# A change to a kernel

A Trainium2 kernel in raw Bass. Each change is traced through the code before it is run; then its result is given, and at the end why.

## The inputs

From the reference program:

~~~python
D_MODEL = 1024
BATCH = 1
SEQ = 256
DEPTH = 2
DEC_BATCH = 8
DEC_SEQ = 4
PAST_LEN = 2048
PAGE_SIZE = 128
N_BRANCH = 4
BRANCH_WIDTH = D_MODEL // N_BRANCH
EPS = 1e-6
GLA_HEADS = 4
GLA_HEAD_K = BRANCH_WIDTH // GLA_HEADS // 2
GLA_HEAD_V = BRANCH_WIDTH // GLA_HEADS
GLA_GATE_RANK = 16
GLA_GATE_TAU = 16.0
GLA_CHUNK = 32
MLA_HEADS = 4
MLA_NOPE_DIM = 64
MLA_ROPE_DIM = 32
MLA_V_DIM = BRANCH_WIDTH // MLA_HEADS
MLA_Q_LORA = 256
MLA_KV_LORA = 128
ROPE_THETA = 10000.0
Q_BLOCK = 128
RWKV_HEADS = 4
RWKV_HEAD = BRANCH_WIDTH // RWKV_HEADS
RWKV_DECAY_LORA = 64
RWKV_A_LORA = 64
RWKV_GATE_LORA = 128
RWKV_LN_EPS = 64e-5
MLSTM_HEADS = 4
MLSTM_HEAD_QK = BRANCH_WIDTH // MLSTM_HEADS
MLSTM_HEAD_V = BRANCH_WIDTH // MLSTM_HEADS
MLSTM_CHUNK = 64
MEM_LEN = 256
CA_HEADS = 4
CA_HEAD_DIM = D_MODEL // CA_HEADS
D_FF = 2816
CONV_W = 3
GLA_SIZES = (GLA_HEADS * GLA_HEAD_K, GLA_HEADS * GLA_HEAD_K, GLA_HEADS * GLA_HEAD_V, GLA_GATE_RANK, GLA_HEADS * GLA_HEAD_V)
~~~

The reference program's inputs, by name, type and shape:

~~~text
x_prompt: float32 [1, 256, 1024]
x_sample: float32 [8, 4, 1024]
mem_prompt: float32 [1, 256, 1024]
cache_ckv: float32 [2, 160, 128, 128]
cache_kpe: float32 [2, 160, 128, 32]
page_table: int32 [8, 16]
cache_mem_k: float32 [2, 8, 256, 4, 256]
cache_mem_v: float32 [2, 8, 256, 4, 256]
state_gla: float32 [2, 8, 4, 32, 64]
state_rwkv: float32 [2, 8, 4, 64, 64]
state_rwkv_shift: float32 [2, 8, 1024]
state_mlstm_c: float32 [2, 8, 4, 64, 64]
state_mlstm_n: float32 [2, 8, 4, 64]
state_mlstm_m: float32 [2, 8, 4]
state_conv: float32 [2, 8, 2, 2816]
norm_pre_mix: float32 [2, 1024]
norm_post_mix: float32 [2, 1024]
norm_pre_ca: float32 [2, 1024]
norm_post_ca: float32 [2, 1024]
norm_pre_ffn: float32 [2, 1024]
norm_post_ffn: float32 [2, 1024]
w_in: float32 [2, 1024, 7352]
gla_w_gate2: float32 [2, 16, 128]
gla_b_gate: float32 [2, 128]
gla_norm: float32 [2, 64]
mla_norm_q: float32 [2, 256]
mla_norm_kv: float32 [2, 128]
mla_w_uq: float32 [2, 256, 384]
mla_w_uk: float32 [2, 4, 128, 64]
mla_w_uv: float32 [2, 4, 128, 64]
rwkv_mu: float32 [2, 1024]
rwkv_w0: float32 [2, 256]
rwkv_w2: float32 [2, 64, 256]
rwkv_a0: float32 [2, 256]
rwkv_a2: float32 [2, 64, 256]
rwkv_g2: float32 [2, 128, 256]
rwkv_k_k: float32 [2, 256]
rwkv_k_a: float32 [2, 256]
rwkv_r_k: float32 [2, 4, 64]
rwkv_ln_w: float32 [2, 256]
rwkv_ln_b: float32 [2, 256]
mlstm_i_bias: float32 [2, 4]
mlstm_f_bias: float32 [2, 4]
mlstm_norm: float32 [2, 256]
w_branch: float32 [2, 4, 256, 1024]
w_out: float32 [2, 1024, 1024]
ca_norm_mem: float32 [2, 1024]
ca_w_q: float32 [2, 1024, 1024]
ca_w_k: float32 [2, 1024, 1024]
ca_w_v: float32 [2, 1024, 1024]
ca_w_o: float32 [2, 1024, 1024]
ffn_w_up: float32 [2, 1024, 5632]
ffn_conv_w: float32 [2, 3, 2816]
ffn_conv_b: float32 [2, 2816]
ffn_w_down: float32 [2, 2816, 1024]
~~~

## The kernel

This version passes the check below. Parts that the changes do not touch are left out, as marked.

~~~python
from contextlib import ExitStack
import numpy as np
import concourse.bass as bass
from concourse import mybir
F32 = mybir.dt.float32
I32 = mybir.dt.int32
ALU = mybir.AluOpType
ACT = mybir.ActivationFunctionType
AX = mybir.AxisListType
P = 128
D = 1024
KD = D // P
L = 2
TP, NB, TS = 256, 8, 4
NS = NB * TS
N = TP + NS
PAGES, PAGE = 16, 128
KV_SLOTS = 5
# ... lines 19 to 23 left out
CH = 64
NCH = TP // CH
TT = [(0, 128), (128, 128), (256, NS)]
# ... lines 27 to 44 left out
for _name, _n in (("gate2", 128), ("uq", 2 * 512), ("uk", 2 * 128), ("uv", 4 * 64), ("wa", 256), ("g2", 256)):
    MAT[_name] = _v
    _v += _n
NMAT = _v
# ... lines 49 to 55 stand in the diff
NCON = _v
SLOT = 16
RING = 5
ROW = 160
# ... lines 60 to 64 left out
def plan():
    tiles, at = [], 0
    def add(stage, index, n, reader, hold=False):
        nonlocal at
        tiles.append((stage, index, at, n, reader))
        if not hold:
            at += n
    for j in range(NF):
        add("in", j, KD, "act")
    at += (-at) % SLOT
    for i in range(3):
        add("in_tok", i, 4 * KD, "act", hold=i < 2)
    for stage, d, n in MIXING:
        add(stage, (d, n), *((KD, "act") if stage == "gate" else (2, "dve")))
    for j in range(KD):
        add("mem_k", j, KD, "act")
    for stage in ("mem_v0", "out", "mem_v1", "ca_q", "ca_o"):
        if stage in ("mem_v0", "mem_v1"):
            add(stage, 0, 4 * KD, "act", hold=True)
# ... lines 84 to 131 left out
PLACE = {stage: k * TIMES[series] for series, stages in STAGES.items() for k, stage in enumerate(stages)}
def program(nc, t_in, t_out):
    with ExitStack() as ctx:
# ... lines 135 to 137 left out
        def S(name):
            name = SERIES.get(name, name)
            if name not in sems:
                sems[name] = ctx.enter_context(nc.semaphore(name))
            return sems[name]
        def at(name, n=1):
            return S(name), n + PLACE.get(name, 0)
# ... lines 145 to 148 left out
        pages = sb("pages", [1, NB * PAGES], I32)
        X = sb("x_residual", [P, KD, N])
        H = sb("h_normed", [P, KD, N])
        O = sb("o_branches", [P, KD, N])
        SQ = sb("squares", [P, KD, N])
        PR = sb("projected", [P, RW, N])
        RE = sb("rwkv_projected", [P, 8, EXT])
# ... lines 156 to 162 stand in the diff
        def carve(word, *shape):
            n = int(np.prod(shape))
            assert word + n <= WORK, (word, n)
            a = work[:, word:word + n]
            if len(shape) == 2:
                a = a.rearrange("p (a b) -> p a b", a=shape[0])
            elif len(shape) == 3:
                a = a.rearrange("p (a b c) -> p a b c", a=shape[0], b=shape[1])
            return a, word + n
        def C(name, n=None, rows=P, r0=0):
            n = {"ident": P, "ones": P}.get(name, 1) if n is None else n
            return con[r0:r0 + rows, CON[name]:CON[name] + n]
# ... lines 175 to 178 left out
        ident = C("ident")
        eps, eps_r, one = C("eps"), C("eps_r"), C("one")
        kv, w0 = [], 0
        for i in range(KV_SLOTS - 1):
            a, w0 = carve(w0, PAGES, ROW)
            kv.append(a)
        lent = ring[:, LENT % RING:LENT % RING + 2, :].rearrange("p a b -> p (a b)")
        kv.append(lent[:, 0:PAGES * ROW].rearrange("p (g r) -> p g r", g=PAGES))
        g0 = w0
        g_t1, w0 = carve(g0, N)
        g_t2, w0 = carve(w0, N)
        g_t3, w0 = carve(w0, N)
        g_cum, w0 = carve(w0, N)
        g_eb, w0 = carve(w0, N)
        g_enb, w0 = carve(w0, N)
        g_ebe, w0 = carve(w0, N)
        g_q, w0 = carve(w0, N)
        g_k, w0 = carve(w0, N)
        g_ke, w0 = carve(w0, N)
        g_ktok, w0 = carve(w0, 3, P)
        g_att, w0 = carve(w0, 3, 512)
        sqf = SQ[:, :, :].rearrange("p a b -> p (a b)")
        g_vb = sqf[:, 0:4 * NB * 64].rearrange("p (h n) -> p h n", h=4)
        g_st, w0 = carve(w0, NCH + 1, 64)
        g_ra, w0 = carve(w0, 2, N)
        g_s0, w0 = carve(w0, NB, 64)
        g_s1, _ = carve(g0, NB, 64)
        m_cqn, w0 = carve(g0, 2, N)
        m_qn, w0 = carve(w0, 2, N)
        m_rr, w0 = carve(w0, 2, N)
        m_ta, w0 = carve(w0, N)
        m_tb, w0 = carve(w0, N)
        m_kt, _ = carve(g0, 4, 512)
        m_ck, w0 = carve(w0, N)
        m_cktok, w0 = carve(w0, 3, P)
# ... lines 214 to 221 stand in the diff
        m_p = [sqf[:, i * 1024:(i + 1) * 1024].rearrange("p (h s) -> p h s", h=4) for i in range(2)]
        m_pt, _ = carve(g0, 2, 4, P)
        m_mx, m_nm, m_sum, m_rec = ([sqf[:, 2048 + 8 * k + 4 * i:2052 + 8 * k + 4 * i] for i in range(2)] for k in range(4))
        m_ps = sqf[:, 0:512]
        m_pts = sqf[:, 512:1024].rearrange("p (i r) -> p i r", i=4)
# ... lines 227 to 237 stand in the diff
        l_x, l_t = O[:, 2, :], O[:, 3, :]
        l_fe, l_ie, l_me = (prf[:, k * EXT:(k + 1) * EXT] for k in range(3))
        l_nm = l_fe[:, 0:N]
# ... lines 241 to 244 left out
        l_g, w0 = carve(m_end, N)
        l_mo, w0 = carve(w0, 1 + NB)
        l_m0, w0 = carve(w0, NB)
        assert L_WORK + 8500 <= m_end
        w0 = L_WORK
        l_gw, w0 = carve(w0, 24)
        l_kw, w0 = carve(w0, 3, 256)
        l_w, w0 = carve(w0, 4, 416)
        l_vb, w0 = carve(w0, 4, NB * 64)
        l_c0, w0 = carve(w0, 2, NB * 64)
        l_n0, w0 = carve(w0, 2, NB)
        l_nbc, w0 = carve(w0, 2, NB, 64)
        l_so, w0 = carve(w0, 2, NB)
        l_qw, w0 = carve(w0, 2, NS)
        l_den, w0 = carve(w0, 2, N)
        l_h, w0 = carve(w0, 2, N)
        l_r, w0 = carve(w0, 2, N)
        l_cp, w0 = carve(w0, 2, 64)
        l_np, w0 = carve(w0, 2)
        r_tw, w0 = carve(0, N)
        r_sg, w0 = carve(w0, N)
        r_s, w0 = carve(w0, 2, N)
        r_a, w0 = carve(w0, 2, N)
        r_g, w0 = carve(w0, 2, N)
        r_kk, w0 = carve(w0, 2, N)
        r_t, w0 = carve(w0, 2, N)
        r_cs, w0 = carve(w0, 2, N)
        r_csx, w0 = carve(w0, 2, N)
        r_cse, w0 = carve(w0, 2, N)
        r_rk, w0 = carve(w0, 2, N)
        r_al, w0 = carve(w0, 2, N)
        r_be, w0 = carve(w0, 2, N)
        r_ka, w0 = carve(w0, 2, N)
        r_rh, w0 = carve(w0, 2, N)
        r_bo, w0 = carve(w0, 2, N)
        r_d = work[:, w0 - 5 * 2 * N:w0 - 5 * 2 * N + 8 * (EXT - 1)].rearrange("p (a b) -> p a b", a=8)
        r_tok, w0 = carve(w0, 4, 256)
        r_at, w0 = carve(w0, 4, P)
        r_tm, w0 = carve(w0, 4, P)
        r_tt, w0 = carve(w0, 4, P)
        r_x, w0 = carve(w0, 4, P)
        r_off, w0 = carve(w0, 4, P)
        r_bt, w0 = carve(w0, 4, P)
        r_rb, w0 = carve(w0, 4, P)
        r_rkm, w0 = carve(w0, 4, P)
        r_bv, w0 = carve(w0, 256)
        r_gt, w0 = carve(w0, 2, P)
        r_u, w0 = carve(w0, 256)
        r_st, w0 = carve(w0, 2, 64)
        r_s0, w0 = carve(w0, 2, NB * 64)
        r_ub = prf[:, 0:2048].rearrange("p (h n) -> p h n", h=4)
        r_vb = prf[:, 2048:4096].rearrange("p (h n) -> p h n", h=4)
        r_sh, w0 = carve(w0, 8, 1 + NB)
        r_tok2, w0 = carve(w0, 4, 256)
        r_bv2, w0 = carve(w0, 256)
        r_gt2, w0 = carve(w0, 2, P)
# ... lines 301 to 308 left out
        c_mem, w0 = carve(0, KD, MEM)
        c_mkt, w0 = carve(w0, KD, MEM)
        c_mv, w0 = carve(w0, 2, D)
# ... lines 312 to 316 left out
        c_pts, w0 = carve(w0, NB, 2, P)
        c_mx, w0 = carve(w0, 8)
        c_nm, w0 = carve(w0, 8)
        c_sum, w0 = carve(w0, 8)
        c_rec, w0 = carve(w0, 8)
# ... lines 322 to 325 left out
        f_f, w0 = carve(0, KF, N)
        f_a, w0 = carve(w0, 2, EXC)
        f_c, w0 = carve(w0, 2, EXC - 2)
        f_s, w0 = carve(w0, KF, 2 * NB)
        f_o, w0 = carve(w0, KF, 2 * (1 + NB))
        def per_batch(ap, n):
            return ap.rearrange("p (b t) -> p b t", t=n)
        def smp(ap):
            return per_batch(ap[:, TP:N], TS)
# ... lines 335 to 358 left out
        with nc.Block() as block:
            @block.sync
            def _(sp):
                sp.dma_start(con[:, :], t_in["const"]).then_inc(S("load_once"), 16)
                sp.dma_start(X[:, :, :], t_in["x"]).then_inc(S("load_once"), 16)
# ... lines 364 to 366 left out
            def _(act):
                act.wait_ge(S("load_once"), 48)
                for k in range(KD):
                    nc.scalar.activation(SQ[:, k, :], X[:, k, :], ACT.Square).then_inc(S("first_sq"), 1)
# ... lines 371 to 381 left out
        with nc.Fori(0, L) as layer:
# ... lines 383 to 392 left out
            with nc.Block() as block:
                @block.sync
                def _(sp):
# ... lines 396 to 400 left out
                    def cache(b):
                        at_b = [sp.value_load(pages[0:1, b * PAGES + p:b * PAGES + p + 1], min_val=0, max_val=POOL - 1)
                                for p in range(PAGES)]
                        if b >= KV_SLOTS:
                            sp.wait_ge(*at("mla_pv", b - KV_SLOTS + 1))
                        for p, page in enumerate(at_b):
                            src = t_in["pool"][bass.ds(layer, 1), bass.ds(page, 1)].rearrange("o g p a -> (o g p) a")
                            sp.dma_start(kv[b % KV_SLOTS][:, p, :], src).then_inc(S(f"kv_full{b % KV_SLOTS}"), 16)
# ... lines 409 to 417 left out
                    sp.wait_ge(*at("mla_pv", KV_SLOTS))
# ... lines 419 to 469 left out
                def _(pe):
                    mm = nc.tensor.matmul
                    def add(out, lhs, rhs):
                        return mm(out, lhs, rhs, start=False, stop=True, skip_group_check=True)
                    def put(out, lhs, rhs):
                        return mm(out, lhs, rhs, start=True, stop=True, skip_group_check=True)
                    def turn(out, in_):
                        k = in_.shape[0]
                        return nc.tensor.transpose(out, in_, ident[0:k, 0:k])
                    fences = [0]
                    def fence(ins):
                        fences[0] += 1
                        ins.then_inc(S("rows_free"), 1)
                        pe.wait_ge(*at("rows_free", fences[0]))
# ... lines 484 to 511 left out
                    def sum_squares(name, ks=range(KD), sq=SQ):
                        for k in ks:
                            pe.wait_ge(*at(name + "_sq", k + 1))
                            last = mm(ps[:, 7, 0:sq.shape[2]], C("ones"), sq[:, k, :], start=k == 0, stop=k == KD - 1)
# ... lines 516 to 528 left out
                        .then_inc(S("gla_z"), 1)
                    for g, t in tiles_of("in_tok"):
                        c0, n = TT[t[1]]
                        gemm(g, None, lhs=lambda k: H[:, k, c0:c0 + n])
# ... lines 533 to 546 stand in the diff
                        b0 = 64 * odd
                        for h in range(4):
                            r = slice(32 * h, 32 * h + 32)
                            for c in range(odd, NCH, 2):
                                last = put(ps[r, 4, c * 64:(c + 1) * 64], g_ktok[b0:b0 + 64, c // 2, r],
                                           VT[b0:b0 + 64, c // 2, h * 64:(h + 1) * 64])
                        if not odd:
                            fence(last)
                    for h in range(4):
                        r = slice(32 * h, 32 * h + 32)
                        last = put(ps[r, 5, :], g_ktok[0:NS, 2, r], g_vb[0:NS, h, :])
                    last.then_inc(S("gla_ds"), 1)
# ... lines 559 to 577 stand in the diff
                    for j in range(2):
                        last = put(ps[:, j, 0:N], C("blk64", P), SQ[:, j, :])
                    last.then_inc(S("gla_ss"), 1)
                    pe.wait_ge(*at("mla_sq"))
                    mm(ps[:, 2, 0:N], C("ones"), O[:, 5, :], start=True, stop=False)
                    mm(ps[:, 2, 0:N], C("ones"), O[:, 6, :], start=False, stop=True)
                    put(ps[:, 3, 0:N], C("ones"), O[:, 7, :]).then_inc(S("mla_ss"), 1)
                    pe.wait_ge(*at("mla_cq"))
                    for j in range(4):
                        for k in range(2):
                            last = mm(ps[:, 2 + j, 0:N], M("uq", k * 512 + j * P, k * 512 + (j + 1) * P), m_cqn[:, k, :],
# ... lines 589 to 591 left out
                    for i, (c0, n) in enumerate(TT):
                        last = turn(ps[0:n, 6, i * P:(i + 1) * P], m_ck[:, c0:c0 + n])
# ... lines 594 to 600 left out
                    for qt in range(2):
                        nk = (qt + 1) * P
                        q = slice(qt * P, (qt + 1) * P)
                        for h in (0, 2, 1, 3):
                            if h == 1:
                                fence(last)
                            r = slice(32 * h, 32 * h + 32)
                            out = ps[:, 2 * qt + h // 2, h % 2 * 256:h % 2 * 256 + nk]
                            put(out, m_ql[:, h, q], m_ck[:, 0:nk])
                            add(out, m_qp[r, q], m_kp[r, 0:nk])
                            last = add(out[:, q], ident, C("bias_tok", P))
                        last.then_inc(S("mla_s"), 1)
                    for qt in range(2):
                        pe.wait_ge(*at("mla_pn", qt + 1))
                        for b in range(qt + 1):
                            for h in range(4):
                                last = turn(ps[:, 4 + b, h * P:(h + 1) * P], m_p[qt][:, h, b * P:(b + 1) * P])
# ... lines 618 to 620 left out
                            pe.wait_ge(*at("mla_olc"))
                        for h in range(4):
                            for b in range(qt + 1):
                                last = mm(ps[:, 6, h * P:(h + 1) * P], m_cktok[:, b, :], m_pt[:, b, h, :],
# ... lines 625 to 638 stand in the diff
                            pe.wait_ge(*at("rotated_packed", b + 1))
                        if n >= 2:
                            pe.wait_ge(*at("pages_copied", n - 1))
                        for i in range(4):
# ... lines 643 to 655 stand in the diff
                        turn(ps[0:1, 7, 0:P], m_top[:, g:g + 1]).then_inc(S("mla_topt"), 1)
                    def maxima_back(g):
                        pe.wait_ge(*at("mla_max_s", g + 1))
                        turn(ps[:, 7, P:P + 1], m_row).then_inc(S("mla_maxt"), 1)
                    def attend(g):
                        pe.wait_ge(*at("mla_p_s", g + 1))
                        for i in range(4):
# ... lines 663 to 696 stand in the diff
                    maxima(g)
                    maxima_back(g)
                    attend(g)
                    outputs(g)
                    pe.wait_ge(*at("mla_ols", NB // 2))
# ... lines 702 to 707 left out
                    for i, (c0, n) in enumerate(TT):
                        turn(ps[0:n, 0, i * 8:i * 8 + 4], l_g[0:4, c0:c0 + n])
                        turn(ps[0:n, 0, i * 8 + 4:i * 8 + 8], l_rows[0:4, L_WE + c0:L_WE + c0 + n])
                    for hp in range(2):
                        sel = C("sel_p", 2 * P, 4)[:, hp * P:(hp + 1) * P]
# ... lines 713 to 715 left out
                    for i, (c0, n) in enumerate(TT):
                        for hp in range(2):
                            c = i % 2 * 256 + hp * P
                            last = turn(ps[0:n, 4 + i // 2, c:c + P], PR[:, MK + hp, c0:c0 + n])
# ... lines 720 to 791 left out
                    def rw_pairs(i):
                        c0, n = TT[i]
# ... lines 794 to 852 left out
                    for c in range(NCH):
# ... lines 854 to 859 left out
                        for h, r, hp in halves:
                            hc = slice(h * 64, (h + 1) * 64)
                            last = mm(ps[s, 0, hc], r_tt[i][s, h, s], r_bv[i][s, hc], start=h == 0, stop=c == 0,
                                      skip_group_check=True)
# ... lines 864 to 870 left out
                        tok = r_tok[i]
# ... lines 872 to 1018 left out
                def _(act):
                    step = Steps(act, "act_step")
                    A = nc.scalar.activation
                    def copy(out, in_, signal=None):
                        step(A(out, in_, ACT.Copy), signal)
                    def wait(name, n=1):
                        act.wait_ge(*at(name, n))
# ... lines 1026 to 1097 left out
                    def exps(g):
                        wait("mla_nm", g + 1)
                        step(A(m_ps, ps[:, g, :], ACT.Exp, bias=m_top[:, g:g + 1], scale=SCALE_MLA, accum_out=m_sums[:, 0:1]))
                        step(A(m_po, m_own[:, NS * g:NS * g + NS], ACT.Exp, bias=m_top[:, g:g + 1], scale=SCALE_MLA,
                               accum_out=m_sums[:, 1:2]), "mla_p_s")
# ... lines 1103 to 1105 left out
                    for b in range(NB):
                        if b == 3:
                            wait("ml_rows")
                            step(A(l_rows[0:4, :], l_rows[0:4, :], ACT.Exp), "ml_exp")
                        for j in range(5):
# ... lines 1111 to 1117 stand in the diff
                    exps(NB // 2 - 1)
                    wait("mla_o")
                    copy(O[:, 2:4, :], ps[:, 0:2, 0:N], "mla_done")
                    wait("ml_gw")
# ... lines 1122 to 1141 left out
                    step(A(r_t, r_t, ACT.Exp, bias=C("kk_b"), scale=-0.5), "rw_inv")
# ... lines 1143 to 1265 left out
                def _(dve):
                    step = Steps(dve, "dve_step")
                    v = nc.vector
                    def wait(name, n=1):
                        dve.wait_ge(*at(name, n))
                    def tt(out, a, b, op, signal=None):
                        step(v.tensor_tensor(out, a, b, op), signal)
                    def ts(out, a, s1, s2, op0, op1=None, signal=None):
                        if op1 is None:
                            step(v.tensor_scalar(out, a, s1, None, op0), signal)
                        else:
                            step(v.tensor_scalar(out, a, s1, s2, op0, op1), signal)
                    def stt(out, a, s, b, op0, op1, signal=None):
                        step(v.scalar_tensor_tensor(out, a, s, b, op0, op1), signal)
                    def copy(out, in_, signal=None):
                        step(v.tensor_copy(out, in_), signal)
                    def fill(out, value, signal=None):
                        step(v.memset(out, value), signal)
                    MUL, ADD, SUB, MAX, MIN = ALU.mult, ALU.add, ALU.subtract, ALU.max, ALU.min
# ... lines 1285 to 1289 left out
                    def residual(name):
                        wait(name + "_rstd")
                        step(v.reciprocal(RS[:, :], RS[:, :]))
                        for k in range(KD):
                            tt(O[:, k, :], O[:, k, :], RS[:, :], MUL)
                            tt(X[:, k, :], X[:, k, :], O[:, k, :], ADD, name + "_done")
                    wait("load_vec", 16)
                    step(v.reciprocal(RS, RS))
# ... lines 1298 to 1301 left out
                    fill(RE[:, :, 0:1], 0.0)
                    copy(RE[:, :, 1 + TP:EXT].rearrange("p a (b t) -> p a b t", t=1 + TS)[:, :, :, 0], r_hs[:, :, :], "halo")
                    wait("gla_z")
                    ts(g_t1, ps[:, 4, 0:N], V("gla_b"), None, ADD)
# ... lines 1306 to 1308 left out
                    step(v.tensor_tensor_scan(g_cum, C("reset", N), g_t2, 0.0, MUL, ADD))
                    tt(chunks(g_t2), bc(chunks(g_cum)[:, :, CH - 1:CH], [P, NCH, CH]), chunks(g_cum), SUB)
                    tt(smp(g_t2), bc(smp(g_cum)[:, :, TS - 1:TS], [P, NB, TS]), smp(g_cum), SUB, "gla_cum")
                    wait("gla_exp")
                    stt(g_q, PR[:, GQ, :], 32.0 ** -0.5, g_eb, MUL, MUL)
                    tt(g_k, PR[:, GK, :], g_enb, MUL)
                    tt(g_ke, PR[:, GK, :], g_ebe, MUL, "gla_k")
                    read_done(dve, "in_tok")
                    tt(g_vb.rearrange("p h (b v) -> p h b v", b=NB)[0:NS],
# ... lines 1318 to 1330 stand in the diff
                    copy(g_st[:, 1, :], ps[:, 4, 0:64])
                    for c in range(1, NCH):
                        e = (c + 1) * CH - 1
                        stt(g_st[:, c + 1, :], g_st[:, c, :], g_eb[:, e:e + 1], ps[:, 4, c * 64:(c + 1) * 64], MUL, ADD)
                    tt(g_s1, g_s0, bc(smp(g_eb)[:, :, TS - 1:TS], [P, NB, 64]), MUL)
# ... lines 1336 to 1343 left out
                    stt(m_ck, PR[:, CKV, :], V("norm_kv"), m_rr[:, 1, :], MUL, MUL)
                    tt(m_ta[0:32, :], PR[64:96, MIX1, :], C("cos", N, 32, 64), MUL)
                    tt(m_tb[0:32, :], PR[96:128, MIX1, :], C("sin", N, 32, 96), MUL)
                    tt(m_kp[0:32, :], m_ta[0:32, :], m_tb[0:32, :], ADD)
                    for r in (32, 64, 96):
                        copy(m_kp[r:r + 32, :], m_kp[0:32, :], "mla_norm" if r == 96 else None)
                    wait("mla_q")
                    copy(m_qn, ps[:, 2:4, 0:N])
                    tt(m_ta, ps[:, 4, 0:N], C("cos", N), MUL)
                    tt(m_tb, ps[:, 5, 0:N], C("sin", N), MUL)
# ... lines 1354 to 1370 stand in the diff
                        step(v.tensor_reduce(m_mx[qt].rearrange("p (a b) -> p a b", a=2),
                                             ps[:, 2 * qt:2 * qt + 2, :].rearrange("p a (b s) -> p a b s", b=2)[:, :, :, 0:nk],
                                             AX.X, MAX))
                        ts(m_nm[qt], m_mx[qt], -SCALE_MLA, None, MUL, signal="mla_max")
                    for qt in range(2):
                        nk = (qt + 1) * P
                        wait("mla_p", qt + 1)
                        step(v.reciprocal(m_rec[qt], m_sum[qt]))
                        p = m_p[qt][:, :, 0:nk]
                        tt(p, p, m_rec[qt].rearrange("p (h o) -> p h o", o=1).broadcast_to([P, 4, nk]), MUL, "mla_pn")
                    def pack_rotated(b):
                        wait(f"kv_full{b % KV_SLOTS}", 16 * PAGES * (b // KV_SLOTS + 1))
                        if b >= 2:
                            wait("pages_turned", 5 * (b - 2) + 1)
                        copy(m_kr[b % 2].rearrange("p (g r) -> p g r", r=32), kv[b % KV_SLOTS][:, :, P:ROW], "rotated_packed")
                    pack_rotated(0)
                    pack_rotated(1)
                    ts(l_x[0:4, :], PR[0:4, MIX2, :], V("f_bias", 0, 4), None, ADD)
                    stt(l_t[0:4, :], l_x[0:4, :], -1.0, l_x[0:4, :], MUL, MIN, "ml_abs")
# ... lines 1390 to 1396 stand in the diff
                    ts(ext_prompt(l_ie[0:4]), PR[0:4, MIX1, 0:TP], V("i_bias", 0, 4), None, ADD)
                    ts(ext_sample(l_ie[0:4]), smp(PR[0:4, MIX1, :]), V("i_bias", 0, 4), None, ADD)
                    wait("load_m0", 16)
# ... lines 1400 to 1403 left out
                    copy(ext_sample(l_fe[0:4]), smp(l_x[0:4]))
                    step(v.tensor_tensor_scan(l_me[0:4, :], l_fe[0:4, :], l_ie[0:4, :], 0.0, ADD, MAX))
                    step(v.tensor_tensor_scan(l_b[0:4, :], C("reset_m", N, 4), l_x[0:4, :], 0.0, MUL, ADD))
                    tt(l_nm[0:4, 0:TP], l_b[0:4, 0:TP], ext_prompt(l_me[0:4]), SUB)
                    tt(smp(l_nm[0:4]), smp(l_b[0:4]), ext_sample(l_me[0:4]), SUB)
                    tt(l_g[0:4, 0:TP], ext_prompt(l_ie[0:4]), l_b[0:4, 0:TP], SUB)
                    tt(smp(l_g[0:4]), ext_sample(l_ie[0:4]), smp(l_b[0:4]), SUB)
# ... lines 1411 to 1413 left out
                    tt(per_batch(rows[:, L_WI:L_WI + NS], TS), smp(l_nm[0:4]), bc(m0, [4, NB, TS]), ADD)
                    ts(rows[:, L_WE:L_WE + TP], l_g[0:4, 0:TP], l_nm[0:4, TP - 1:TP], None, ADD)
                    nm_end = smp(l_nm[0:4])[:, :, TS - 1:TS]
                    tt(per_batch(rows[:, L_WE + TP:L_WE + N], TS), smp(l_g[0:4]), bc(nm_end, [4, NB, TS]), ADD)
                    copy(l_mo[0:4, 0:1], l_me[0:4, TP:TP + 1])
# ... lines 1419 to 1450 stand in the diff
                    wait("ml_turned")
                    copy(l_gw[:, 0:16], ps[:, 0, 0:16])
                    copy(l_gw[0:NS, 16:24], ps[0:NS, 0, 16:24], "ml_gw")
                    for i, (c0, n) in enumerate(TT):
                        c = i % 2 * 256
                        tt(l_kw[0:n, i, :].rearrange("p (h k) -> p h k", h=4),
                           ps[0:n, 4 + i // 2, c:c + 256].rearrange("p (h k) -> p h k", h=4),
                           l_gw[0:n, i * 8 + 4:i * 8 + 8].rearrange("p (h o) -> p h o", o=1).broadcast_to([n, 4, 64]), MUL)
# ... lines 1459 to 1461 left out
                    tt(l_vb.rearrange("p h (b v) -> p h b v", b=NB)[0:NS],
                       VT[0:NS, 2, 256:512].rearrange("p (h o v) -> p h o v", h=4, o=1).broadcast_to([NS, 4, NB, 64]),
                       C("batch", NB, NS).rearrange("p (o b u) -> p o b u", o=1, u=1).broadcast_to([NS, 4, NB, 64]), MUL)
                    copy(l_nbc, l_n0.rearrange("p a (b o) -> p a b o", o=1).broadcast_to([P, 2, NB, 64]))
                    tt(r_d, RE[:, :, 0:EXT - 1], RE[:, :, 1:EXT], SUB)
                    for h in range(4):
# ... lines 1468 to 1471 left out
                        for j in (2 * h, 2 * h + 1):
                            stt(SQ[:, j, 0:TP], r_d[:, j, 0:TP], V("mu", j), ext_prompt(RE[:, j, :]), MUL, ADD)
                            stt(smp(SQ[:, j, :]), per_batch(r_d[:, j, TP:EXT - 1], 1 + TS)[:, :, 1:1 + TS], V("mu", j),
# ... lines 1475 to 1485 left out
                    for hp in range(2):
                        c0 = l_c0[:, hp, :].rearrange("p (b v) -> p b v", b=NB)
# ... lines 1488 to 1676 left out
        with nc.Block() as block:
            @block.sync
            def _(sp):
                sp.dma_start(t_out["y"], X[:, :, :]).then_inc(S("store_y"), 16)
# ... lines 1681 to 1687 left out
def constants():
    c = np.zeros((P, NCON), np.float32)
    def put(name, a):
        c[:a.shape[0], CON[name]:CON[name] + a.shape[1]] = a
    i = np.arange(P)
    row, col = i[:, None], i[None, :]
    put("ident", np.eye(P))
    put("ones", np.ones((P, P)))
    put("blk64", (row // 64 == col // 64) * 1.0)
    same, r4, c4 = row // CH == col // CH, row[:NS], col[:, :NS]
    put("upper", (same & (row <= col)) * 1.0)
    put("strict", (same & (row < col)) * 1.0)
# ... lines 1700 to 1702 left out
    for j in range(6):
        s = 1 << j
        later = (row // (2 * s) == col // (2 * s)) & (row // s % 2 == 0) & (col // s % 2 == 1)
        c[:, CON["level"] + j * P:CON["level"] + (j + 1) * P] = later
        if j == 0:
            put("level0", later.T * 1.0)
    put("bias_tok", np.where(col <= row, 0.0, NEG))
    m = np.zeros((P, 416))
# ... lines 1711 to 1721 stand in the diff
        at = CON["sel_p"] + h // 2 * P + h % 2 * 64
        c[h, at:at + 64] = 1
    put("batch", (np.arange(NS)[:, None] // TS == np.arange(NB)[None, :]) * 1.0)
    half = 16
    freq = (np.float32(10000.0) ** (-np.arange(half, dtype=np.float32) / np.float32(half))).astype(np.float32)
    pos = np.concatenate([np.arange(TP), PAGES * PAGE + np.arange(NS) % TS]).astype(np.float32)
    ang = (pos[None, :] * freq[:, None]).astype(np.float32).astype(np.float64)
    put("cos", np.tile(np.cos(ang), (8, 1)))
    put("sin", np.tile(np.concatenate([-np.sin(ang), np.sin(ang)]), (4, 1)))
    first = np.r_[np.arange(TP) % CH == 0, np.arange(NS) % TS == 0]
# ... lines 1732 to 1737 left out
def col(a, n):
# ... lines 1739 to 1745 left out
def stream(i, l):
# ... lines 1747 to 1754 left out
    tok = np.concatenate([w[:, 256:512], w[:, o_ml + 512:o_ml + 768]], 1)
# ... lines 1756 to 1771 left out
def kernel(**inputs):
# ... lines 1773 to 1839 left out
    tok = lambda t: t.transpose(0, 2, 1)
# ... lines 1841 to 1845 left out
    mm = tok(o["ml_m_ps"])
# ... lines 1847 to 1857 left out
~~~

## The check

Each version is built for the chip and then run in the instruction-level simulator with its race detector on. The run must end, and the outputs must be finite and agree with the reference within bounds. A version can fail by a data race, a semaphore race, a deadlock, NaN or inf, wrong values, a read of memory that it has not written, or a refusal by the build. The simulator fills memory that was never written with NaN and refuses most reads of bytes that still belong to an earlier tile. The race detector takes semaphore waits and drains, with what follows from them, as order. Queue order serves between TensorE's matmuls and transposes, except in the row-tile case below; on another engine it does not order a compute instruction's write after an earlier compute instruction's read, whatever the distance. It also counts as data races, when nothing orders them, two engines on one PSUM bank and 32-partition quadrant, reads included; two matmuls from different row tiles of one tiling mode into one bank and quadrant; and two Pool instructions in which different Q7 cores both read or both write the same 16 partitions, the cores being counted from each operand's start partition. A wait on an engine's compute instruction covers its earlier compute instructions. Most reads of SBUF or PSUM bytes last written under another tensor's name are refused, padding included.

## Change 1, to the kernel above

~~~diff
--- before.py
+++ after.py
@@ -49,7 +49,7 @@
 _v, CON = 0, {}
 for _name, _n in (("ident", 128), ("ones", 128), ("blk64", 128), ("upper", 128), ("strict", 128), ("upper_s", NS),
                   ("strict_s", NS), ("level", 6 * 128), ("level0", 128), ("bias_tok", 128), ("bias_m", 416),
-                  ("bias_own", 128), ("sum_own", 64), ("mem_own", NB), ("sel_h", 4 * 128), ("sel_p", 2 * 128), ("batch", NB), ("cos", N), ("sin", N),
+                  ("bias_own", 128), ("sum_own", 128), ("sel_own", 32), ("mem_own", NB), ("sel_h", 4 * 128), ("sel_p", 2 * 128), ("batch", NB), ("cos", N), ("sin", N),
                   ("reset", N), ("reset_m", N), ("eps", 1), ("eps_r", 1), ("one", 1), ("kk_b", 1)):
     CON[_name] = _v
     _v += _n
@@ -156,7 +156,7 @@
         VT = sb("values_by_token", [P, 3, 512])
         RS = sb("rstd", [P, N])[:, :]
         r_hs = sb("rwkv_last_rows", [P, 8, NB])
-        WORK = 17500
+        WORK = 17960
         L_WORK = 8640
         work = sb("work", [P, WORK])
         ps = ctx.enter_context(nc.psum_tensor("banks", [P, 8, 512], F32))
@@ -214,8 +214,8 @@
         m_kp, w0 = carve(w0, N)
         m_qp, w0 = carve(w0, N)
         m_ql, w0 = carve(w0, 4, N)
-        m_qz, w0 = carve(w0, 64 * NB + 48)
-        m_qpz, w0 = carve(w0, 64 * NB)
+        m_qz, w0 = carve(w0, NB // 2, 96)
+        m_qpz, w0 = carve(w0, NB // 2, 288)
         m_ol, w0 = carve(w0, 4, N)
         m_top, w0 = carve(w0, NB // 2)
         m_otop, m_end = carve(w0, NB // 2)
@@ -227,11 +227,12 @@
         m_own = sqf[:, 1024:1024 + P]
         m_po = sqf[:, 1152:1152 + NS]
         m_pot = sqf[0:NS, 1280:1280 + P]
-        m_os = sqf[0:64, 1408:1408 + P]
+        m_os = work[:, g0 + 2048:g0 + 2304]
+        m_selr = sqf[:, 1408:1440]
         m_row = sqf[0:1, 1536:1536 + P]
         m_tops = sqf[0:1, 1664:1664 + NS]
         m_sums = sqf[:, 1700:1702]
-        m_recs = sqf[0:64, 1702:1703]
+        m_recs = sqf[:, 1702:1703]
         m_krt = sqf[:, 1792:2304]
         m_kr = [O[:, :, :].rearrange("p a b -> p (a b)")[:, 4 * N + i * 512:4 * N + (i + 1) * 512] for i in range(2)]
         prf = PR[:, :, :].rearrange("p a b -> p (a b)")
@@ -533,14 +534,12 @@
                     read_done(pe, "in_tok")
                     pe.wait_ge(*at("gla_k"))
                     for i, (c0, n) in enumerate(TT):
-                        last = turn(ps[0:n, 3, i * P:(i + 1) * P], g_ke[:, c0:c0 + n])
+                        last = turn(ps[0:n, 7, i * P:(i + 1) * P], g_ke[:, c0:c0 + n])
                     last.then_inc(S("gla_turned"), 1)
-                    for h in range(4):
-                        r = slice(32 * h, 32 * h + 32)
-                        if h:
-                            fence(last)
-                        for i, (c0, n) in enumerate(TT):
-                            last = put(ps[0:n, i, h * n:(h + 1) * n], g_k[r, c0:c0 + n], g_q[r, c0:c0 + n])
+                    for i, (c0, n) in enumerate(TT):
+                        for h in range(4):
+                            r = slice(32 * h, 32 * h + 32)
+                            last = put(ps[0:n, h, c0:c0 + n], g_k[r, c0:c0 + n], g_q[r, c0:c0 + n])
                     last.then_inc(S("gla_att"), 1)
                     pe.wait_ge(*at("gla_kt"))
                     for odd in range(2):
@@ -559,19 +558,17 @@
                     pe.wait_ge(*at("gla_attm"))
                     pe.wait_ge(*at("gla_state"))
                     o_heads = [(h, slice(32 * h, 32 * h + 32), ps[64 * (h % 2):64 * (h % 2) + 64, 6 + h // 2, :]) for h in range(4)]
-                    for h, r, out in o_heads:
-                        for i, (c0, n) in enumerate(TT[:2]):
-                            last = put(out[:, c0:c0 + n], VT[0:n, i, h * 64:(h + 1) * 64], g_att[0:n, i, h * n:(h + 1) * n])
-                            for c in (2 * i, 2 * i + 1):
-                                if c:
-                                    last = add(out[:, c * CH:(c + 1) * CH], g_st[r, c, :], g_q[r, c * CH:(c + 1) * CH])
+                    for i, (c0, n) in enumerate(TT):
+                        for h, r, out in o_heads:
+                            last = mm(out[:, c0:c0 + n], VT[0:n, i, h * 64:(h + 1) * 64], g_att[0:n, i, h * n:(h + 1) * n],
+                                      start=i == 0, stop=True, skip_group_check=True)
                     fence(last)
-                    for h, r, out in o_heads:
-                        last = put(out[:, TP:N], VT[0:NS, 2, h * 64:(h + 1) * 64], g_att[0:NS, 2, h * NS:(h + 1) * NS])
-                    fence(last)
-                    for h, r, out in o_heads:
-                        for b in range(NB):
-                            j = TP + b * TS
+                    for c in range(1, NCH):
+                        for h, r, out in o_heads:
+                            last = add(out[:, c * CH:(c + 1) * CH], g_st[r, c, :], g_q[r, c * CH:(c + 1) * CH])
+                    for b in range(NB):
+                        j = TP + b * TS
+                        for h, r, out in o_heads:
                             last = add(out[:, j:j + TS], g_s0[r, b, :], g_q[r, j:j + TS])
                     last.then_inc(S("gla_o"), 1)
                     pe.wait_ge(*at("gla_sq"))
@@ -625,14 +622,14 @@
                                           start=b == 0, stop=b == qt)
                         last.then_inc(S("mla_ol"), 1)
                     pe.wait_ge(*at("mla_qs"))
-                    def q_rows(b, k):
-                        c = 64 * b + 48 - 16 * k
-                        return m_qz[:, c:c + 64]
+                    put(ps[:, 7, 0:P], ident, C("bias_own", P))
                     for b in range(NB):
-                        out = ps[64 * (b % 2):64 * (b % 2) + 64, 7, NS * (b // 2):NS * (b // 2) + NS]
-                        mm(out, q_rows(b, 0), m_ck[:, TP:N], start=b < 2, stop=False, skip_group_check=True)
-                        add(out, m_qpz[0:32, 64 * b:64 * b + 64], m_kp[0:32, TP:N])
-                    add(ps[:, 7, 0:P], ident, C("bias_own", P)).then_inc(S("mla_own"), 1)
+                        g, f = b // 2, b % 2
+                        add(ps[0:NS, 7, NS * g:NS * g + NS], m_qz[:, g, 32 * f:32 * f + 32], m_ck[:, TP:N])
+                    for b in range(NB):
+                        g, f = b // 2, b % 2
+                        last = add(ps[0:NS, 7, NS * g:NS * g + NS], m_qpz[0:32, g, P * f:P * f + 32], m_kp[0:32, TP:N])
+                    last.then_inc(S("mla_own"), 1)
                     def turns(b, j):
                         n = 5 * b + j
                         if j == 0:
@@ -643,13 +640,12 @@
                             src = kv[b % KV_SLOTS][:, 4 * i + j - 1, 0:P] if j else m_kr[b % 2][:, i * P:(i + 1) * P]
                             last = turn(ps[:, 4 + n % 2, i * P:(i + 1) * P], src)
                         last.then_inc(S("pages_turned"), 1)
-                    def scores(b, j):
-                        out = ps[64 * (b % 2):64 * (b % 2) + 64, b // 2, :]
-                        if j == 0:
-                            pe.wait_ge(*at("pages_copied", 5 * b + 1))
-                            mm(out, m_qpz[:, 64 * b:64 * b + 64], m_krt, start=True, stop=False)
-                        pe.wait_ge(*at("pages_copied", 5 * b + j + 2))
-                        last = mm(out, q_rows(b, j), m_kt[:, j, :], start=False, stop=j == 3)
+                    def scores(b):
+                        g, f = b // 2, b % 2
+                        pe.wait_ge(*at("pages_copied", 5 * b + 5))
+                        mm(ps[:, g, :], m_qpz[:, g, P * f:P * f + P], m_krt, start=f == 0, stop=True, skip_group_check=True)
+                        for j in range(4):
+                            last = add(ps[32 * j:32 * j + 32, g, :], m_qz[:, g, 32 * f:32 * f + 32], m_kt[:, j, :])
                         last.then_inc(S("page_scores"), 1)
                     def maxima(g):
                         pe.wait_ge(*at("mla_top", g + 1))
@@ -663,34 +659,39 @@
                             turn(ps[:, 6, i * P:(i + 1) * P], m_ps[:, i * P:(i + 1) * P])
                         turn(ps[0:NS, 7, 2 * P:3 * P], m_po).then_inc(S("mla_pt_s"), 1)
                         pe.wait_ge(*at("mla_pts", g + 1))
-                        put(ps[0:64, 7, 384:385], C("sum_own", 64), m_sums[:, 0:1])
-                        add(ps[0:64, 7, 384:385], C("sum_own", 64), m_sums[:, 1:2])
+                        put(ps[:, 7, 384:385], C("sum_own", P), m_sums[:, 0:1])
+                        add(ps[:, 7, 384:385], C("sum_own", P), m_sums[:, 1:2])
                         for b in (2 * g, 2 * g + 1):
-                            f = b % 2
-                            out = ps[32 * f:32 * f + 16, 7, P:2 * P]
-                            for p in range(PAGES):
-                                r = 64 * f + 16 * (p % 4)
-                                mm(out, m_pts[:, p // 4, r:r + 16], kv[b % KV_SLOTS][:, p, 0:P], start=p == 0, stop=False)
-                            last = mm(out, m_pot[:, 64 * f:64 * f + 16], m_cktok[0:NS, 2, :], start=False, stop=True)
+                            c = P + P * (b % 2)
+                            for i in range(4):
+                                for j in range(4):
+                                    r = slice(32 * j, 32 * j + 32)
+                                    mm(ps[r, 7, c:c + P], m_pts[:, i, r], kv[b % KV_SLOTS][:, 4 * i + j, 0:P],
+                                       start=i == 0 and b % 2 == 0, stop=True, skip_group_check=True)
+                            last = add(ps[0:NS, 7, c:c + P], m_pot[:, 0:NS], m_cktok[0:NS, 2, :])
                             last.then_inc(S("mla_pv"), 1)
                     def outputs(g):
                         pe.wait_ge(*at("mla_os", g + 1))
-                        turn(ps[:, 7, 0:64], m_os).then_inc(S("mla_ot"), 1)
+                        for f in range(2):
+                            last = put(ps[:, 7, 16 * f:16 * f + 16], m_os[:, P * f:P * f + P], m_selr[:, 16 * f:16 * f + 16])
+                        last.then_inc(S("mla_ot"), 1)
+                    turns(0, 0)
+                    turns(0, 1)
                     for b in range(NB):
                         g = b // 2 - 1
-                        turns(b, 0)
-                        turns(b, 1)
-                        for j in range(4):
-                            if j < 3:
-                                turns(b, j + 2)
-                            scores(b, j)
-                            if b % 2 == 0 and g >= 0:
-                                if j == 0:
-                                    maxima(g)
-                                if j == 1:
-                                    maxima_back(g)
-                            elif b % 2 and g >= 0 and j == 0:
-                                outputs(g)
+                        turns(b, 2)
+                        if b % 2 == 0 and g >= 0:
+                            maxima(g)
+                        elif g >= 0:
+                            outputs(g)
+                        turns(b, 3)
+                        if b % 2 == 0 and g >= 0:
+                            maxima_back(g)
+                        turns(b, 4)
+                        if b + 1 < NB:
+                            turns(b + 1, 0)
+                            turns(b + 1, 1)
+                        scores(b)
                         if b % 2 == 0 and g >= 0:
                             attend(g)
                     g = NB // 2 - 1
@@ -1111,7 +1112,7 @@
                             n = 5 * b + j
                             wait("pages_turned", n + 1)
                             if b:
-                                wait("page_scores", 4 * (b - 1) + max(j, 1))
+                                wait("page_scores", b)
                             copy(m_kt[:, j - 1, :] if j else m_krt, ps[:, 4 + n % 2, :], "pages_copied")
                         if b % 2 == 0 and b:
                             exps(b // 2 - 1)
@@ -1318,13 +1319,13 @@
                        VT[0:NS, 2, 0:256].rearrange("p (h o v) -> p h o v", h=4, o=1).broadcast_to([NS, 4, NB, 64]),
                        C("batch", NB, NS).rearrange("p (o b u) -> p o b u", o=1, u=1).broadcast_to([NS, 4, NB, 64]), MUL)
                     wait("gla_turned")
-                    copy(g_ktok[:, 0:2, :], ps[:, 3, 0:2 * P].rearrange("p (a b) -> p a b", a=2))
-                    copy(g_ktok[0:NS, 2, :], ps[0:NS, 3, 2 * P:3 * P], "gla_kt")
+                    copy(g_ktok[:, 0:2, :], ps[:, 7, 0:2 * P].rearrange("p (a b) -> p a b", a=2))
+                    copy(g_ktok[0:NS, 2, :], ps[0:NS, 7, 2 * P:3 * P], "gla_kt")
                     wait("gla_att")
                     for i, (c0, n) in enumerate(TT):
                         m = C("upper", P) if i < 2 else C("upper_s", NS, NS)
                         tt(g_att[0:n, i, 0:4 * n].rearrange("p (h t) -> p h t", h=4),
-                           ps[0:n, i, 0:4 * n].rearrange("p (h t) -> p h t", h=4),
+                           ps[0:n, 0:4, c0:c0 + n],
                            m.rearrange("p (o t) -> p o t", o=1).broadcast_to([n, 4, n]), MUL, "gla_attm" if i == 2 else None)
                     wait("gla_ds")
                     wait("load_gla", 16)
@@ -1354,17 +1355,19 @@
                     tt(m_qp, m_ta, m_tb, ADD)
                     copy(m_cktok[:, 0:2, :], ps[:, 6, 0:2 * P].rearrange("p (a b) -> p a b", a=2))
                     copy(m_cktok[0:NS, 2, :], ps[0:NS, 6, 2 * P:3 * P], "mla_qn")
-                    qpz = m_qpz.rearrange("p (b k q) -> p b k q", b=NB, k=4)
+                    qpz = m_qpz.rearrange("p g (f z) -> p g f z", f=2)
+                    qz = m_qz.rearrange("p g (f z) -> p g f z", f=2)
+                    def pairs(ap):
+                        return ap[:, TP:N].rearrange("p (g f t) -> p g f t", f=2, t=TS)
                     fill(m_qz, 0.0)
                     fill(m_qpz, 0.0)
                     for h in range(4):
-                        copy(qpz[0:32, :, 0, TS * h:TS * h + TS], smp(m_qp)[32 * h:32 * h + 32])
+                        copy(qpz[0:32, :, :, TS * h:TS * h + TS], pairs(m_qp[32 * h:32 * h + 32]))
                     for k in range(1, 4):
-                        copy(qpz[32 * k:32 * k + 32, :, k, :], qpz[0:32, :, 0, :])
+                        copy(qpz[32 * k:32 * k + 32, :, :, 32 * k:32 * k + 16], qpz[0:32, :, :, 0:16])
                     wait("mla_qlc")
                     for h in range(4):
-                        copy(m_qz[:, 0:64 * NB].rearrange("p (b z) -> p b z", b=NB)[:, :, 48 + TS * h:48 + TS * h + TS],
-                             smp(m_ql[:, h, :]), "mla_qs" if h == 3 else None)
+                        copy(qz[:, :, :, TS * h:TS * h + TS], pairs(m_ql[:, h, :]), "mla_qs" if h == 3 else None)
                     for qt in range(2):
                         nk = (qt + 1) * P
                         wait("mla_s", qt + 1)
@@ -1390,7 +1393,6 @@
                     wait("mla_own")
                     copy(m_own, ps[:, 7, 0:P])
                     step(v.tensor_reduce(m_otop, ps[:, 7, 0:P].rearrange("p (g k) -> p g k", k=NS), AX.X, MAX), "mla_own_max")
-                    fill(m_os, 0.0)
                     pack_rotated(2)
                     fill(l_fe[0:4, :], NEG)
                     fill(l_ie[0:4, :], 0.0)
@@ -1419,32 +1421,30 @@
                     copy(l_mo[0:4, 1:1 + NB].rearrange("p (b o) -> p b o", o=1), ext_sample(l_me[0:4])[:, :, TS - 1:TS])
                     tt(rows[:, L_SO:L_SO + NB].rearrange("p (b o) -> p b o", o=1), m0, nm_end, ADD, "ml_rows")
                     for g in range(NB // 2):
-                        wait("page_scores", 8 * g + 8)
+                        wait("page_scores", 2 * g + 2)
                         step(v.tensor_reduce(m_top[:, g:g + 1], ps[:, g, :], AX.X, MAX))
                         tt(m_top[:, g:g + 1], m_top[:, g:g + 1], m_otop[:, g:g + 1], MAX, "mla_top")
                         wait("mla_topt", g + 1)
-                        step(v.tensor_reduce(m_tops.rearrange("p (f q) -> p f q", f=2),
-                                             ps[0:1, 7, 0:P].rearrange("p (f k q) -> p f q k", f=2, k=4), AX.X, MAX))
-                        copy(m_row.rearrange("p (f k q) -> p f k q", f=2, k=4),
-                             m_tops.rearrange("p (f o q) -> p f o q", f=2, o=1).broadcast_to([1, 2, 4, 16]), "mla_max_s")
+                        step(v.tensor_reduce(m_tops, ps[0:1, 7, 0:P].rearrange("p (k q) -> p q k", k=4), AX.X, MAX))
+                        copy(m_row.rearrange("p (k q) -> p k q", k=4),
+                             m_tops.rearrange("p (o q) -> p o q", o=1).broadcast_to([1, 4, 32]), "mla_max_s")
                         wait("mla_maxt", g + 1)
                         ts(m_top[:, g:g + 1], ps[:, 7, P:P + 1], -SCALE_MLA, None, MUL, signal="mla_nm")
+                        if 2 * g + 3 < NB:
+                            pack_rotated(2 * g + 3)
                         wait("mla_pt_s", g + 1)
                         if g:
                             wait("mla_pv", 2 * g)
                         copy(m_pot, ps[0:NS, 7, 2 * P:3 * P])
                         copy(m_pts, ps[:, 6, :].rearrange("p (i r) -> p i r", i=4), "mla_pts")
-                        if 2 * g + 3 < NB:
-                            pack_rotated(2 * g + 3)
                         wait("mla_pv", 2 * g + 2)
-                        step(v.reciprocal(m_recs, ps[0:64, 7, 384:385]))
-                        ts(m_os[0:16], ps[0:16, 7, P:2 * P], m_recs[0:16], None, MUL)
-                        ts(m_os[32:48], ps[32:48, 7, P:2 * P], m_recs[32:48], None, MUL, signal="mla_os")
+                        step(v.reciprocal(m_recs, ps[:, 7, 384:385]))
+                        ts(m_selr, C("sel_own", 32), m_recs, None, MUL)
+                        copy(m_os, ps[:, 7, P:3 * P], "mla_os")
                         wait("mla_ot", g + 1)
                         j = TP + 2 * TS * g
                         copy(m_ol[:, :, j:j + 2 * TS].rearrange("p h (f t) -> p h f t", f=2),
-                             ps[:, 7, 0:64].rearrange("p (f r) -> p f r", f=2)[:, :, 0:16].rearrange("p f (h t) -> p h f t", h=4),
-                             "mla_ols")
+                             ps[:, 7, 0:32].rearrange("p (f h t) -> p h f t", f=2, h=4), "mla_ols")
                         if 2 * g + 4 < NB:
                             pack_rotated(2 * g + 4)
                     wait("mla_done")
@@ -1711,11 +1711,11 @@
     m[:, 0:128] = m[:, 256:384] = np.where(row <= col, 0.0, NEG)
     m[:NS, 384:416] = np.where(same4 & (r4 <= c4), 0.0, NEG)
     put("bias_m", m)
-    half, part, tok = row // 64, row // 16 % 4, row % TS
+    part, half, tok = row // 32, row // 16 % 2, row % TS
     group, key = np.arange(P)[None, :] // NS, np.arange(P)[None, :] % NS
     put("bias_own", np.where((part == 0) & (key // TS == 2 * group + half) & (key % TS <= tok), 0.0, NEG))
-    col = np.arange(64)[None, :]
-    put("sum_own", ((half == col // 32) & (row % 16 == col % 16)) * 1.0)
+    put("sum_own", (row % 32 == np.arange(P)[None, :] % 32) * 1.0)
+    put("sel_own", (row % 32 == np.arange(32)[None, :]) * 1.0)
     put("mem_own", (row % NS // TS == np.arange(NB)[None, :]) * 1.0)
     for h in range(4):
         c[h, CON["sel_h"] + h * P:CON["sel_h"] + (h + 1) * P] = 1
~~~

### Trace

1. Hunks in order.
- Constants: `sum_own` 64→128, new `sel_own` 32.
- `WORK` 17500→17960.
- `m_qz` becomes [4,96], `m_qpz` [4,288].
- `m_os` moves to work[g0+2048:g0+2304]; new `m_selr`; `m_recs` on 128 rows.
- GLA PE: `g_ke` turns go to bank 7, head h's attention to bank h, fences dropped.
- GLA output: accumulation reordered in banks 6, 7.
- `mla_own`: bank 7, rows 0:32.
- `scores(b)`: one `page_scores` per b.
- `attend`, `outputs` and the PE loop order.
- ACT wait becomes `page_scores` b.
- DVE: `g_ktok`, `g_att`, query packing, removed `fill(m_os)`, maxima, early `pack_rotated(2g+3)`, `m_selr`, `m_os`, `m_ol`.
- Constant values.

2. Does the carve fit? g0 = 4·16·160 = 10240. m_cqn, m_qn, m_rr, m_ta, m_tb reach 12544; m_ck 12832; m_cktok 13216; m_kp 13504; m_qp 13792; m_ql 14944; m_qz 15328; m_qpz 16480; m_ol 17632; m_end 17640. `l_g`, `l_mo`, `l_m0` add 288+9+8 = 17945, under 17960. `L_WORK + 8500` = 17140 also holds. SBUF grows by 460+96 words, about 2.2 KB per partition. The full total needs RW, the ring and sizes on omitted lines, so it cannot be formed.

3. Does `m_os` at 12288..12544 hit live data? `m_kt` ends at exactly 12288. `m_tb` spans 12256..12544, and its last printed read is `tt(m_qp, m_ta, m_tb, ADD)`, on DVE before. `l_vb` (11096..13144) is written by DVE after the last `wait("mla_ot", g + 1)`. `copy(m_os, ps[:, 7, P:3 * P], "mla_os")` writes all 256 words on all rows, so the missing fill costs nothing, provided PSUM is written there (step 9).

4. GLA attention: row tile 32h writes only bank h. The Trainium skill's PSUM page makes two row tiles in one bank and quadrant the hazard; no bank here has two, so the fences are not needed. The turns use 384 columns of bank 7. DVE reads them before `gla_kt`, which PE waits for before banks 6 and 7 receive outputs. DVE's `ps[0:n, 0:4, c0:c0 + n]` is head-major, matching `g_att[..., h*n]`, and stays out of banks 4 and 5, where PE writes meanwhile.

5. GLA output. At i=0, start clears bank 6+h//2 on quadrants 2(h%2) and 2(h%2)+1; the four heads are disjoint in bank × quadrant. i=1 (columns 128:256) and i=2 (256:288) find clear bits and overwrite. i=2 has K=32 on row tile 0; the adds with row tile h follow `fence(last)`. After it, each region sees only row tile h: c=1..3, then b=0..7 at columns 256+4b. Bits are set there, so they accumulate. K=128 followed by K=32 at row 0 is two tiling modes, not two row tiles of one mode, and queue order serves.

6. Query packing. `qz` has z=48: f=0 lies at 0..15, f=1 at 48..63. The slice 32f:32f+32 puts them at offsets 0 and 16, with zeros elsewhere. `qpz` has z=144: f=1, k=3 is at 144+96..255, offset 112 within 128:256. f=0, k=3 ends at 111 in 0:128. No slice holds another half's queries. `pairs` gives [32,4,2,4], equal to its target, three free dimensions. Each copy has one input, so the two-input quadrant warning does not apply.

7. Own scores: `put` of `bias_own` starts all of bank 7, columns 0:128. Adds go to rows 0:32, columns 32g; for b=7, g=3, columns 96:128. Row 16f+4h+t fits `part, half = row // 32, row // 16 % 2`. Other parts stay NEG. All K=32 adds use row tile 0.

8. `scores(b)`: for b=0 start covers 128 rows and f=1 rows receive zeros; b=1 adds. Row block j uses `m_kt[:, j]`, whose column block i is page 4i+j, and `m_krt` rows 32j. The count is 8 per layer: ACT waits for b, DVE for 2g+2, both equal to scores finished. Whether an omitted table gives `page_scores` or `rows_free` a fixed count is not shown.

9. `attend`: block j of `m_pts[:, i, r]` meets page 4i+j. Starts at b even, i=0 clear each quadrant; the sums in column 384 keep their data, complete by then. Odd b writes columns 256:384 with no start. Earlier transpose bits there were cleared by the sum `put`, and none is set before the first odd write, which overwrites. All four quadrants and both column blocks are written. The `m_pot` term enters quadrant 0 with K=32, row tile 0. Cross-half rows hold finite products.

10. Normalisation: `sum_own` adds rows equal modulo 32, hence all four parts plus own. `m_selr` is the selector times the reciprocal; `m_selr[:, 16f:16f+16]` picks half f and sums the four blocks. Output columns are (f h t), as the `m_ol` copy reads. The max over k with q=32 and the broadcast back fit the same row order. The removed `col` redefinition leaves the 128-wide one; no later printed line of `constants` uses it.

11. Could the new PE order deadlock? n=5b+j waits for `pages_copied` n−1. turns(b+1,0) and (b+1,1) wait for copies 5b+4 and 5b+5, needing turns through (b,4) and `page_scores` b, which scores(b−1) gave. turns(b+1,2) needs copy 5(b+1), thus scores(b), already issued.
- b=0, 1: rotated 2 and 3 come from the packs ahead of the g loop.
- b=2: maxima(0) and maxima_back(0) run, DVE signals `mla_nm`, then packs 3 without waiting for attend; turns(3,0) can go. ACT finishes b=2's copies and runs exps(0), then attend(0). The moved pack is what keeps this acyclic.
- b=3: outputs(0) gives `mla_ot` before turns(4,0) needs pack 4. pages_turned 11 is met.
- b=4: pack 5 needs slot 0 refilled, allowed by `mla_pv` 1 from attend(0). b=5: pack 6 needs `mla_pv` 2. b=6: pack 7 needs `mla_pv` 3, from attend(1).
- b=7: no further turns; the tail serves g=3.

12. Are reused buffers ordered? Bank 7: outputs(g) waits for `mla_os`, after DVE's reads; maxima(g+1) waits for `mla_top` g+2, after the `m_ol` copy. `m_selr` and `m_os` are rewritten only after DVE waited for the previous `mla_ot`. `m_kt` and `m_krt` are overwritten by ACT only after the whole scores(b−1). Banks 4 and 5 alternate with copies of n−2 done. `m_kr[b % 2]` waits for `pages_turned` 5(b−2)+1. DVE and ACT read bank g while PE writes bank g+1.

13. No fault follows from the printed lines. The riskiest new access is turns(b+1,0) ahead of scores(b) and attend(g), closed by `pack_rotated(2 * g + 3)` standing before `wait("mla_pt_s", g + 1)`. What remains open is the SBUF total and the omitted semaphore tables. The forecast is that the version passes.

Verdict before the run: it passes the check (chance of passing: 84 in 100).

### Result

The version passed the check.

## Why change 1 passed

A near version deadlocked:

~~~text
DeadlockException: Deadlock detected!
simulate(): machine quiescent with 7 timeline(s) still parked — deadlock:
  Core 0: PE waits for DVE, DVE waits for PE.
  The program has branches, so an instruction said to be still to come may never run.
  Core 0: PE is stuck at I-3406 (EventSemaphore, just before kernel.py:479): rotated_packed (Sem155) is 3 and must be >= 4. DVE I-7616 (TensorCopy, kernel.py:1282) adds 1 on each pass of its loop, and DVE is stuck in that loop at I-7692; 7 more instructions would add to it.
[cut]
~~~

From that version to this one:

~~~diff
--- before.py
+++ after.py
@@ -1431,4 +1431,6 @@
                         wait("mla_maxt", g + 1)
                         ts(m_top[:, g:g + 1], ps[:, 7, P:P + 1], -SCALE_MLA, None, MUL, signal="mla_nm")
+                        if 2 * g + 3 < NB:
+                            pack_rotated(2 * g + 3)
                         wait("mla_pt_s", g + 1)
                         if g:
@@ -1436,6 +1438,4 @@
                         copy(m_pot, ps[0:NS, 7, 2 * P:3 * P])
                         copy(m_pts, ps[:, 6, :].rearrange("p (i r) -> p i r", i=4), "mla_pts")
-                        if 2 * g + 3 < NB:
-                            pack_rotated(2 * g + 3)
                         wait("mla_pv", 2 * g + 2)
                         step(v.reciprocal(m_recs, ps[:, 7, 384:385]))
~~~

The riskiest place is the new PE order. At the end of pass b, `turns(b + 1, 0)` is issued before `scores(b)` and `attend(g)`, and it waits for `rotated_packed` b+2.

In pass b=2 that is `turns(3, 0)`, which needs 4. Two packs precede `mla_own`'s wait and `pack_rotated(2)` follows it, so three are done. The fourth is `pack_rotated(3)`, in DVE's g=0 pass. Here it stands after `"mla_nm"` and before `wait("mla_pt_s", g + 1)`. It needs only the cache load and `pages_turned` 6, both independent of `attend(0)`.

In the near version the pack stood after `wait("mla_pt_s", g + 1)`. `mla_pt_s` comes from `attend(0)`, which PE issues after `turns(3, 0)`. The message shows PE held with `rotated_packed` 3 against 4, and DVE waiting for PE. It does not name DVE's semaphore; `mla_pt_s` is likely, and moving only this pack cured it.

The rule comes from the code: each engine runs its own stream in order, so a signal must not stand behind a wait whose own signal needs it. Later packs hold too: pack 5 needs `mla_pv` 1 and pack 7 needs `mla_pv` 3, both issued by PE in earlier passes.

On a chip. No chip run of this version is shown, and a pass in the simulator leaves that open.

The trace in hindsight. The forecast was right. Step 11 decided it: it followed b=2 and named the early pack as what keeps the waits acyclic, which is what the near version's run shows.

One count there is false: `turns(b+1,2)` "needs copy 5(b+1)". With n = 5(b+1)+2 the wait is for `pages_copied` n−1 = 5b+6; that copy does wait for `page_scores` b+1, so the conclusion stands.

Step 8 left `page_scores` and `rows_free` in omitted tables open, and step 2 the SBUF total. The pass settles these for this build and simulator run.

To carry over. When one engine's loop is reordered so that it needs the next item before it finishes the current one, find where the other engine produces that item, and check that no wait ahead of it depends on work the first engine now issues later.
